# A change to a kernel

A Trainium2 kernel in raw Bass. Each change is traced through the code before it is run; then its result is given, and at the end why.

## The inputs

From the reference program:

~~~python
D_MODEL = 1024
BATCH = 1
SEQ = 1024
DEPTH = 1
DEC_BATCH = 8
DEC_SEQ = 8
PAST_LEN = 8192
PAGE_SIZE = 128
EPS = 1e-6
CONV_W = 4
LRU_WIDTH = D_MODEL
LRU_BLOCKS = 16
LRU_BLOCK = LRU_WIDTH // LRU_BLOCKS
LRU_C = 8.0
GLA_HEADS = 4
GLA_DK = D_MODEL // (2 * GLA_HEADS)
GLA_DV = D_MODEL // GLA_HEADS
GLA_RANK = 16
GLA_TAU = 16.0
GLA_CHUNK = 64
SSD_HEADS = 16
SSD_HEADDIM = D_MODEL // SSD_HEADS
SSD_WIDTH = SSD_HEADS * SSD_HEADDIM
SSD_GROUPS = 2
SSD_STATE = 64
SSD_CHUNK = 64
SSD_CONV_CH = SSD_WIDTH + 2 * SSD_GROUPS * SSD_STATE
MEM_TOKENS = 256
XA_HEADS = 4
XA_HD = D_MODEL // XA_HEADS
D_FF = 256 * (-(-(8 * D_MODEL) // (3 * 256)))
N_BRANCH = 3
IN_SIZES = (LRU_WIDTH, LRU_WIDTH,
            GLA_HEADS * GLA_DK, GLA_HEADS * GLA_DK, GLA_HEADS * GLA_DV, GLA_HEADS * GLA_DV, GLA_RANK,
            SSD_WIDTH, SSD_CONV_CH, SSD_HEADS,
            N_BRANCH * D_MODEL)
N_IN = sum(IN_SIZES)
kernel_name = 'hybrid_lru_gla_ssd_decoder_step'
~~~

The reference program's inputs, by name, type and shape:

~~~text
x_prompt: float32 [1, 1024, 1024]
x_sample: float32 [8, 8, 1024]
mem_prompt: float32 [1, 256, 1024]
state_lru_h: float32 [1, 8, 1024]
state_lru_conv: float32 [1, 8, 3, 1024]
state_gla_S: float32 [1, 8, 4, 128, 256]
state_ssd_h: float32 [1, 8, 16, 64, 64]
state_ssd_conv: float32 [1, 8, 3, 1280]
cache_mem_k: float32 [1, 8, 256, 4, 256]
cache_mem_v: float32 [1, 8, 256, 4, 256]
norm_mix: float32 [1, 1024]
w_in: float32 [1, 1024, 10528]
lru_conv_w: float32 [1, 4, 1024]
lru_conv_b: float32 [1, 1024]
lru_wa: float32 [1, 16, 64, 64]
lru_ba: float32 [1, 1024]
lru_wx: float32 [1, 16, 64, 64]
lru_bx: float32 [1, 1024]
lru_lambda: float32 [1, 1024]
w_lru_out: float32 [1, 1024, 1024]
gla_w_alpha: float32 [1, 16, 512]
gla_b_alpha: float32 [1, 512]
gla_norm: float32 [1, 256]
w_gla_out: float32 [1, 1024, 1024]
ssd_conv_w: float32 [1, 4, 1280]
ssd_conv_b: float32 [1, 1280]
ssd_dt_bias: float32 [1, 16]
ssd_a_log: float32 [1, 16]
ssd_d: float32 [1, 16]
ssd_norm: float32 [1, 1024]
w_ssd_out: float32 [1, 1024, 1024]
w_mix_out: float32 [1, 1024, 1024]
norm_xattn: float32 [1, 1024]
norm_mem: float32 [1, 1024]
w_xq: float32 [1, 1024, 1024]
w_xk: float32 [1, 1024, 1024]
w_xv: float32 [1, 1024, 1024]
w_xo: float32 [1, 1024, 1024]
norm_ffn: float32 [1, 1024]
w_ffn_gate: float32 [1, 1024, 2816]
w_ffn_up: float32 [1, 1024, 2816]
w_ffn_down: float32 [1, 2816, 1024]
norm_final: float32 [1024]
~~~

## The kernel

This version passes the check below. Parts that the changes do not touch are left out, as marked.

~~~python
from contextlib import ExitStack
import concourse.bass as bass
from concourse import mybir
F32 = mybir.dt.float32
F32R = mybir.dt.float32r
ALU = mybir.AluOpType
ACT = mybir.ActivationFunctionType
AX_X = mybir.AxisListType.X
P = 128
D = 1024
DT = D // P
LP = 1024
# ... lines 13 to 15 left out
T = LP + TS
TT = LP // P
GROUPS = [(0, 384), (384, 384), (768, 320)]
# ... lines 19 to 22 left out
SH, HD, NS = 16, 64, 64
# ... lines 24 to 31 left out
SLOTS = 3
GELU_C = 0.7978845608028654
C_LX, C_LG, C_Q, C_K, C_V, C_R, C_LOW = 0, 1024, 2048, 2560, 3072, 4096, 5120
C_Z, C_XBC, C_DT, C_GATE = 5136, 6160, 7440, 7456
R_CONV, R_H0, R_CW, R_CB, R_BA, R_BX, R_LAM = 0, 24, 32, 36, 37, 38, 39
R_NMIX, R_NX, R_NFFN, R_NFIN, R_NMEM, R_NSSD, R_GLA, NROW = 40, 41, 42, 43, 44, 45, 46, 47
Q_CONV, Q_CW, Q_CB, QROW = 0, 24, 28, 29
def plan():
    w, jobs = [], ["pk0", "pk1"]
    def banks(name, n=len(GROUPS)):
        jobs.extend(f"{name}:{g}" for g in range(n))
    def use(tiles, *names, n=len(GROUPS)):
        for name in names:
            banks(name, n)
        if len(tiles) == 2 and len(w) % SLOTS == SLOTS - 1:
            tiles = tiles[::-1]
        w.extend((*tile, f"{names[-1]}:{n - 1}") for tile in tiles)
    for c in range(TT + 1):
        banks(f"xt{c}", 2)
    def out_jobs(b, name):
        for t in range(DT):
            if b < 2 or t:
                use([("in", C_GATE + b * D + t * P)], f"og{b}_{t}")
            use([(name, t * P)], f"ob{b}_{t}")
    for t in range(DT):
        use([("in", C_LX + t * P)], f"lx{t}")
        use([("in", C_LG + t * P)], f"lg{t}")
        if t == 0:
# ... lines 60 to 67 stand in the diff
        banks(f"ga{h}")
        use([("in", C_Q + h * P)], f"gq{h}")
        use([("in", C_K + h * P)], f"gk{h}")
        for v in range(2):
            use([("in", C_R + h * DV + v * P)], f"gr{h}_{v}")
        use([("in", C_V + h * DV), ("in", C_V + h * DV + P)], f"gv{h}", n=5)
        banks(f"gt{h}")
        for c in range(TT + 1):
            banks(f"go{h}_{c}")
    out_jobs(1, "gla_out")
    jobs.append("dtt")
    for t in range(CT):
        use([("in", C_XBC + t * P)], f"sx{t}")
        if t:
            banks(f"st{t - 1}")
    for t in range(DT):
        use([("in", C_Z + t * P)], f"sz{t}")
        banks(f"zt{t - 1}" if t else "qt")
    banks(f"zt{DT - 1}")
    banks("ss0", 2)
    banks("ss1", 2)
    for q in range(2 * TT):
        banks(f"sy{q}")
# ... lines 91 to 100 left out
    use([("in", C_GATE + 2 * D)], "og2_0")
    out_jobs(2, "ssd_out")
    for t in range(DT):
        use([("mix", t * P)], f"mx{t}")
        if t in (4, 5):
            banks(f"mt{t - 4}", 2)
    for t in range(DT):
        use([("xk", t * P)], f"mk{t}", n=1)
# ... lines 109 to 112 left out
    for t in range(DT):
        use([("xv", t * P)], f"mv{t}", n=1)
# ... lines 115 to 119 left out
    for t in range(DT):
        use([("xq", t * P)], f"xq{t}")
# ... lines 122 to 129 left out
    for t in range(DT):
        use([("xo", t * P)], f"xo{t}")
    banks("fn")
    for c in range(FC + 1):
        for i in range(2 if c < FC else 0):
            use([("fg", (2 * c + i) * P)], f"fg{c}_{i}")
            use([("fu", (2 * c + i) * P)], f"fu{c}_{i}")
        for i in range(2 if c else 0):
            use([("fd", (c - 1, i))], *(f"fd{c - 1}_{t}" for t in range(4 * i, 4 * i + 4)))
# ... lines 139 to 141 left out
WLIST, JOBS = plan()
RING = 6
JOB = {name: n for n, name in enumerate(JOBS)}
STEP = {name: n + 1 for n, name in enumerate(("eps", "sc", "nb", "dt_raw", "dt_done", "h_zero", "dab", "cz"))}
STEP |= {name: n + 1 for n, name in enumerate(("lam_exp", "dt_exp", "yi", "mem_std"))}
FIRST_W = {}
for _n, _tile in enumerate(WLIST):
    FIRST_W.setdefault(_tile[:2], _n)
def build(nc, ins, outs):
    I, O = ins, outs
    ctx = ExitStack()
    with ctx:
# ... lines 154 to 158 left out
        arena = sb("arena", [P, (4 * DT * T) + SLOTS * DT * P + 8])
        def at(name, shape, dt, offset):
            return nc.alloc_sbuf_tensor_at(name, shape, dt, offset=base + offset)
        HALF = 4 * DT * T
        Hh = at("Hh", [P, DT, T], F32R, 0)
        Hl = at("Hl", [P, DT, T], F32R, HALF)
# ... lines 165 to 175 left out
        Wh = sb("Wh", [P, SLOTS, DT, P], F32R)
        Wr = at("Wr", [P, SLOTS, DT, P], F32, 4 * HALF)
        Wl = at("Wl", [P, SLOTS, DT, P], F32R, 4 * HALF)
# ... lines 179 to 199 left out
        def wk(i, n=WT, off=0):
            return WK[:, i * WT + off:i * WT + off + n]
# ... lines 202 to 258 left out
        merged = nc.dram_tensor("merged", (3, DT, P, T), F32, kind="Internal").ap()
        dt_scr = nc.dram_tensor("dt_scr", (SH, T), F32, kind="Internal").ap()
        x_scr = nc.dram_tensor("x_scr", ((TT + 1) * P, D), F32, kind="Internal").ap()
        z_scr = nc.dram_tensor("z_scr", ((TT + 1) * P, D), F32, kind="Internal").ap()
        ps_ready = [sem(f"ps_ready{i}") for i in range(RING)]
        ps_free = [sem(f"ps_free{i}") for i in range(RING)]
        w_loaded = [sem(f"w_loaded{i}") for i in range(SLOTS)]
# ... lines 266 to 276 left out
        NW = len(WLIST)
        def ready(eng, name):
            n = JOB[name]
            eng.wait_ge(ps_ready[n % RING], n // RING + 1)
        def read(eng, name):
            n = JOB[name]
            eng.wait_ge(ps_free[n % RING], n // RING + 1)
# ... lines 284 to 287 left out
        def branch_done(eng, b):
            if b == 0:
                eng.wait_ge(S("y_lo"), DT)
            elif b == 1:
# ... lines 292 to 298 left out
        def bank(name):
            return PS[:, JOB[name] % RING]
        def done(ins, name):
            ins.then_inc(ps_ready[JOB[name] % RING], 1)
        def freed(ins, name):
            ins.then_inc(ps_free[JOB[name] % RING], 1)
        n_stores = [0]
        sems = {}
        def S(name):
            if name not in sems:
                sems[name] = sem(name)
            return sems[name]
        def seqs(ap):
            return ap[:, LP:T].rearrange("p (b l) -> p b l", b=NB)
        def bc(ap, n):
            return ap.unsqueeze(2).broadcast_to([ap.shape[0], ap.shape[1], n])
        def mid(ap, n):
            return ap.unsqueeze(1).broadcast_to([ap.shape[0], n, ap.shape[1]])
        block = ctx.enter_context(nc.Block())
        @block.sync
        def _(sp):
            src = {"in": "w_in", "lru_out": "w_lru_out", "gla_out": "w_gla_out", "ssd_out": "w_ssd_out",
                   "mix": "w_mix_out", "xk": "w_xk", "xv": "w_xv", "xq": "w_xq", "xo": "w_xo",
                   "fg": "w_ffn_gate", "fu": "w_ffn_up"}
            for n, (kind, col, _) in enumerate(WLIST):
                if n >= SLOTS:
                    ready(sp, WLIST[n - SLOTS][2])
                if kind == "fd":
                    c, half = col
# ... lines 328 to 333 stand in the diff
        @block.gpsimd
        def _(pool):
            chain = [0]
            def link(ins):
                chain[0] += 1
                ins.then_inc(masks, 1)
                pool.wait_ge(masks, chain[0])
            def select(tile, compare, pattern, base, cm, fill=0.0):
                link(pool.affine_select(out=tile, in_=tile, pattern=pattern, compare_op=compare, fill=fill,
                                        base=base, channel_multiplier=cm))
            GE = ALU.is_ge
            link(pool.memset(ident[:], 0.0))
            select(ident[:], ALU.not_equal, [[-1, P]], 0, 1, 1.0)
            for tile in (ones, m_le, m_gt, m_ch, s_le, s_gt, seqcol, seqm):
                link(pool.memset(tile[:], 1.0))
            link(pool.memset(rmask, 1.0))
            select(m_le[:], GE, [[1, P]], 0, -1)
            select(m_gt[:], GE, [[-1, P]], -1, 1)
            select(m_ch[:], GE, [[1, P]], 0, -1)
            ch = m_ch[:].rearrange("p (a c) -> p a c", a=2)
            select(ch, GE, [[-GCH, 2], [0, GCH]], 0, 1)
            sl = s_le[:].rearrange("p (b c) -> p b c", b=NB)
            select(sl, GE, [[LS, NB], [1, LS]], 0, -1)
            select(sl, GE, [[-LS, NB], [0, LS]], 0, 1)
            sg = s_gt[:].rearrange("p (b c) -> p b c", b=NB)
            select(sg, GE, [[-LS, NB], [-1, LS]], -1, 1)
            select(sg, GE, [[LS, NB], [0, LS]], LS - 1, -1)
            select(seqcol[:], GE, [[-LS, NB]], 0, 1)
            select(seqcol[:], GE, [[LS, NB]], LS - 1, -1)
            select(seqm[:], GE, [[-LS, NB], [1, TS]], 0, 0)
            select(seqm[:], GE, [[LS, NB], [-1, TS]], LS - 1, 0)
            link(pool.memset(rmask[:, 0:LP].rearrange("p (a c) -> p a c", c=GCH)[:, :, 0:1], 0.0))
            link(pool.memset(seqs(rmask)[:, :, 0:1], 0.0))
            assert chain[0] == NMASK, chain[0]
            splits = [0]
# ... lines 369 to 374 stand in the diff
                    pool.tensor_tensor(Wl[:, n % SLOTS], Wr[:, n % SLOTS], Wh[:, n % SLOTS].bitcast(F32),
                                       ALU.subtract).then_inc(w_split, 1)
                splits[0] = max(splits[0], end)
            split_to(FIRST_W["in", C_Z + 7 * P] + 1 + SLOTS)
            def weight_x(q, part=None):
                c, g = divmod(q, 2)
                n = P if c < TT else TS
                dt = DTK[0:n, 0, c, :]
                x = pairs(wk(3)[0:n, g * 512:(g + 1) * 512])
                def per_head(ap):
                    ap = ap[0:n, 8 * g:8 * g + 8].rearrange("p (k a) -> p k a", a=2)
                    return ap.unsqueeze(3).broadcast_to([n, 4, 2, HD])
                if part != "skip":
                    pool.wait_ge(S(f"xs_in{g}"), 16 * (c + 1))
                    pool.wait_ge(S("wj"), c + 1)
                if part != "skip" and c < TT:
                    if q >= 2:
                        ready(pool, f"sy{q - 2}:0")
                    pool.tensor_tensor(XW(q).rearrange("p k (a d) -> p k a d", a=2), x, per_head(WJ(c)), ALU.mult)
                elif part != "skip":
                    dst = pairs(wk(5)[0:TS, g * 512:(g + 1) * 512])
                    pool.tensor_tensor(dst, x, per_head(WJ(c)), ALU.mult).then_inc(S("wx2"), 1)
                if part != "state":
# ... lines 398 to 415 left out
        def _(pe):
            def project_group(name, w, g, Rh, Rl, last=True):
                t0, n = GROUPS[g]
                free_bank(pe, f"{name}:{g}")
                for k in range(DT):
                    for i, (L, R) in enumerate(((Wh, Rh), (Wh, Rl), (Wl, Rh))):
                        mm = pe.matmul(bank(f"{name}:{g}")[:, 0:n], L[:, w % SLOTS, k, :], R[:, k, t0:t0 + n],
# ... lines 423 to 426 left out
            def project(name, w, Rh, Rl):
                pe.wait_ge(w_split, w + 1)
                for g in range(len(GROUPS)):
                    project_group(name, w, g, Rh, Rl)
            def project_by_tile(names, w, by_tile):
                pe.wait_ge(w_split, w + 2)
                for name in names:
                    for g in range(len(GROUPS)):
                        free_bank(pe, f"{name}:{g}")
                for k in range(DT):
                    pe.wait_ge(S(by_tile[0]), by_tile[1] + k + 1)
                    for j, name in enumerate(names):
                        for i, (L, R) in enumerate(((Wh, Hh), (Wh, Hl), (Wl, Hh))):
                            for g, (t0, n) in enumerate(GROUPS):
                                mm = pe.matmul(bank(f"{name}:{g}")[:, 0:n], L[:, (w + j) % SLOTS, k, :],
# ... lines 442 to 445 left out
            def project_tokens(name, w, Ah=Hh, Al=Hl):
                pe.wait_ge(w_split, w + 2)
                slots = slice(w % SLOTS, w % SLOTS + 2) if w % SLOTS < SLOTS - 1 else slice(0, SLOTS, SLOTS - 1)
                for c in range(TT + 1):
# ... lines 450 to 452 left out
                    for k in range(DT):
                        for i, (A, W) in enumerate(((Ah, Wh), (Al, Wh), (Ah, Wl))):
# ... lines 455 to 470 left out
            def fp32_all(name, lhsT, rhs):
                for g, (t0, n) in enumerate(GROUPS):
# ... lines 473 to 475 left out
            def out_jobs(b, kind):
                for t in range(DT):
                    if b < 2 or t:
                        project(f"og{b}_{t}", FIRST_W["in", C_GATE + b * D + t * P], Hh, Hl)
                    if t == 0:
                        branch_done(pe, b)
                    project(f"ob{b}_{t}", FIRST_W[kind, t * P], Yh, Yl)
# ... lines 483 to 488 left out
                mm = turn(bank("pk1")[:, k * QROW:(k + 1) * QROW], WK[0:QROW, WT + k * P:WT + (k + 1) * P], QROW)
            done(mm, "pk1")
            for c in range(TT + 1):
                n = P if c < TT else TS
                pe.wait_ge(S("x_scaled"), c + 1)
                for k in range(DT):
                    if k % 4 == 0:
                        free_bank(pe, f"xt{c}:{k // 4}")
                    mm = turn(bank(f"xt{c}:{k // 4}")[:, (k % 4) * P:(k % 4) * P + n],
                              wk(5 + c % 2)[0:n, k * P:(k + 1) * P], n)
                    if k % 4 == 3:
                        done(mm, f"xt{c}:{k // 4}")
            pe.wait_ge(w_split, 2)
            for g in range(len(GROUPS)):
                pe.wait_ge(S("h_lo"), min(3 * g + 3, TT + 1))
                for w, name in enumerate(("lx0", "lg0")):
                    project_group(name, w, g, Hh, Hl)
            for t in range(DT):
                if t:
                    project(f"lx{t}", FIRST_W["in", C_LX + t * P], Hh, Hl)
                    project(f"lg{t}", FIRST_W["in", C_LG + t * P], Hh, Hl)
                if t == 0:
                    pe.wait_ge(S("wax"), 64)
# ... lines 512 to 519 stand in the diff
                    free_bank(pe, f"lt:{k // 4}")
                mm = turn(bank(f"lt:{k // 4}")[0:36, (k % 4) * P:(k % 4 + 1) * P], CB[:, k, :], P)
                if k % 4 == 3:
                    done(mm, f"lt:{k // 4}")
            out_jobs(0, "lru_out")
            V = WK[:, 6 * WT:8 * WT].rearrange("p (c v) -> p c v", c=TT + 1)
            KEt = wk(1).rearrange("p (c d) -> p c d", c=TT + 1)
            QT, KT = wk(0)[:, 0:T], wk(4)[:, 0:T]
            def log_gates(h):
                read(pe, "low:2")
                pe.wait_ge(S(f"wal{h % 2}"), 16 * (h // 2 + 1))
                fp32_all(f"ga{h}", CB[0:16].rearrange("p k c -> p (k c)")[:, h % 2 * P:h % 2 * P + P], wk(3)[0:16])
            log_gates(0)
            for h in range(GH):
                A = [YA[:, i] for i in (2 * h, 2 * h + 1, DT + 2 * h, DT + 2 * h + 1)]
                project(f"gq{h}", FIRST_W["in", C_Q + h * P], Hh, Hl)
                project(f"gk{h}", FIRST_W["in", C_K + h * P], Hh, Hl)
                for v in range(2):
                    project(f"gr{h}_{v}", FIRST_W["in", C_R + h * DV + v * P], Hh, Hl)
                wv = min(FIRST_W["in", C_V + h * DV], FIRST_W["in", C_V + h * DV + P])
                project_tokens(f"gv{h}", wv)
                pe.wait_ge(S("ke"), h + 1)
                turn_tile(f"gt{h}", A[0])
                att = lambda c: A[1][:, c % 2 * P:c % 2 * P + P]
# ... lines 544 to 599 left out
                        pe.matmul(bank(f"{name}:0")[0:n, 0:DV], att(c)[0:n, 0:n], V[0:n, c, :], start=True, stop=False,
                                  skip_group_check=True)
                        pe.wait_ge(S("kem"), h + 1)
                        for b in range(NB):
                            e = h * 24 + 16 + b
                            pe.wait_ge(S("s_upd"), e - 1)
                            mm = pe.matmul(PM[:, 0, 0:256] if b % 2 == 0 else bank(f"{name}:2")[:, 0:256], KEm[:, b, :],
                                           V[0:TS, c, :], start=True, stop=True)
                            if b < NB - 1:
                                mm.then_inc(S("ds"), 1)
                            else:
                                done(mm, f"{name}:2")
                            gla_state_in(pe, h, b)
                            mm = pe.matmul(bank(f"{name}:0")[0:n, 0:DV], QZ[:, b, :], Sb(b), start=False,
                                           stop=(b == NB - 1), skip_group_check=True)
                            if b < NB - 1:
                                mm.then_inc(S("sb_int"), 1)
                    done(mm, f"{name}:0")
                    if c:
                        turn_o(c - 1)
                if h + 1 < GH:
                    log_gates(h + 1)
                turn_o(TT)
# ... lines 623 to 629 stand in the diff
                mm = turn(bank("dtt")[0:n, c * SH:(c + 1) * SH], wk(6)[0:SH, c * P:c * P + n], SH)
            done(mm, "dtt")
            for t in range(CT):
                project(f"sx{t}", FIRST_W["in", C_XBC + t * P], Hh, Hl)
                if t:
                    pe.wait_ge(S("s_act"), t)
                    turn_tile(f"st{t - 1}", wk(4) if t - 1 < DT else bT)
            for t in range(DT + 1):
                if t < DT:
                    project(f"sz{t}", FIRST_W["in", C_Z + t * P], Hh, Hl)
                if t:
                    read(pe, f"sz{t - 1}:2")
                    turn_tile(f"zt{t - 1}", wk(3 + (t - 1) % 2))
                else:
                    pe.wait_ge(S("sconv"), CT)
                    for k in range(CT):
                        if k % 4 == 0:
                            free_bank(pe, f"qt:{k // 4}")
                        mm = turn(bank(f"qt:{k // 4}")[0:27, (k % 4) * P:(k % 4 + 1) * P], CQ[:, k, :], P)
                        if k % 4 == 3 or k == CT - 1:
                            done(mm, f"qt:{k // 4}")
            def sums(c):
                n = P if c < TT else TS
# ... lines 653 to 774 left out
            project("og2_0", FIRST_W["in", C_GATE + 2 * D], Hh, Hl)
# ... lines 776 to 778 left out
            def sum_up(i, name):
                for g, (t0, n) in enumerate(GROUPS):
# ... lines 781 to 793 left out
            def project_memory(name, w):
# ... lines 795 to 797 left out
                for k in range(DT):
                    for i, (L, R) in enumerate(((Wh, MNh), (Wh, MNl), (Wl, MNh))):
                        mm = pe.matmul(bank(name)[:, 0:M], L[:, w % SLOTS, k, :], R[:, k, :],
# ... lines 801 to 809 left out
            for t in range(DT):
                name, w = f"mx{t}", FIRST_W["mix", t * P]
                pe.wait_ge(w_split, w + 1)
                if t == 0:
                    for g in range(3):
                        free_bank(pe, f"mx0:{g}")
                    for k in range(DT):
                        pe.wait_ge(S("mi_lo"), k + 1)
                        for i, (L, R) in enumerate(((Wh, Hh), (Wh, Hl), (Wl, Hh))):
                            for g, (t0, n) in enumerate(GROUPS):
                                pe.matmul(bank(f"mx0:{g}")[:, 0:n], L[:, w % SLOTS, k, :], R[:, k, t0:t0 + n],
                                          start=(k == 0 and i == 0), stop=False, skip_group_check=True)
                for g in range(3):
                    if t:
                        project_group(name, w, g, Hh, Hl, last=False)
# ... lines 825 to 834 left out
            for t in range(DT):
                project_memory(f"mk{t}", FIRST_W["xk", t * P])
# ... lines 837 to 840 left out
            for t in range(DT):
                if t == 4:
                    read(pe, "vt0:1")
                project_memory(f"mv{t}", FIRST_W["xv", t * P])
# ... lines 845 to 849 left out
            project_by_tile(("xq0", "xq1"), FIRST_W["xq", 0], ("nrm_lo", 0))
            for t in range(2, DT):
                project(f"xq{t}", FIRST_W["xq", t * P], Hh, Hl)
# ... lines 853 to 949 left out
            for t in range(DT):
                project(f"xo{t}", FIRST_W["xo", t * P], Hh, Hl)
            sum_up(1, "fn")
            for c in range(FC + 1):
                if c < FC:
                    if c == 0:
                        project_by_tile(("fg0_0", "fu0_0"), FIRST_W["fg", 0], ("nrm_lo", DT))
                    for i in range(1 if c == 0 else 0, 2):
                        for kind in ("fg", "fu"):
                            project(f"{kind}{c}_{i}", FIRST_W[kind, (2 * c + i) * P], Hh, Hl)
                if c:
                    e = c - 1
                    pe.wait_ge(S("f_lo"), 2 * c)
                    for t in range(DT):
                        name = f"fd{e}_{t}"
                        w = FIRST_W["fd", (e, t // 4)]
                        pe.wait_ge(w_split, w + 1)
                        for g, (t0, n) in enumerate(GROUPS):
                            free_bank(pe, f"{name}:{g}")
                            for k in range(2):
                                for i, (L, R) in enumerate(((Wh, Fh), (Wh, Fl), (Wl, Fh))):
                                    lhsT = L[:, w % SLOTS].rearrange("p (k a) m -> p k (a m)", k=2)[:, k, t % 4 * P:(t % 4 + 1) * P]
# ... lines 972 to 991 left out
        def _(act):
# ... lines 993 to 999 left out
            def all_groups(name, dst, func, bias=0.0, scale=1.0):
                for g, (t0, n) in enumerate(GROUPS):
# ... lines 1002 to 1004 left out
                for g in range(len(GROUPS)):
# ... lines 1006 to 1009 left out
            def out_jobs(b):
# ... lines 1011 to 1038 left out
                for k in range(DT):
# ... lines 1040 to 1043 left out
                    act.activation(Hh[:, k], MI(k), ACT.Copy).then_inc(S("mi_hi"), 1)
# ... lines 1045 to 1048 left out
            for row, name, n in ((R_CW, "lru_conv_w", CW), (R_CB, "lru_conv_b", 1), (R_BA, "lru_ba", 1),
# ... lines 1050 to 1052 left out
                src = I[name][0] if n > 1 else I[name]
                act.dma_start(wk(0)[row:row + n, 0:D], src).then_inc(packs, 16)
            act.dma_start(wk(0)[R_NFIN:R_NFIN + 1, 0:D], I["norm_final"].unsqueeze(0)).then_inc(packs, 16)
            act.dma_start(wk(0)[R_CONV:R_CONV + NB * HIST, 0:D],
                          I["state_lru_conv"][0].rearrange("b k f -> (b k) f")).then_inc(packs, 16)
            act.dma_start(wk(0)[R_H0:R_H0 + NB, 0:D], I["state_lru_h"][0]).then_inc(packs, 16)
            act.dma_start(wk(0)[R_GLA:R_GLA + 1, 0:GH * DK], I["gla_b_alpha"]).then_inc(packs, 16)
            act.dma_start(wk(0)[R_GLA:R_GLA + 1, GH * DK:GH * DK + DV], I["gla_norm"]).then_inc(packs, 16)
            pq = WK[:, WT:WT + SCC]
            act.dma_start(pq[Q_CONV:Q_CONV + NB * HIST],
                          I["state_ssd_conv"][0].rearrange("b k f -> (b k) f")).then_inc(packs, 16)
            act.dma_start(pq[Q_CW:Q_CW + CW], I["ssd_conv_w"][0]).then_inc(packs, 16)
            act.dma_start(pq[Q_CB:Q_CB + 1], I["ssd_conv_b"]).then_inc(packs, 16)
            for i, name in enumerate(("lru_wa", "lru_wx")):
                blocks = I[name][0].rearrange("(t two) i j -> two i t j", two=2)
# ... lines 1068 to 1070 left out
            def load_x(c):
# ... lines 1072 to 1074 left out
                x = I["x_prompt"][0, c * P:c * P + n] if c < TT else I["x_sample"].rearrange("b l f -> (b l) f")
# ... lines 1076 to 1078 left out
            def split_x(c):
# ... lines 1080 to 1082 left out
                act.activation(Hh[:, :, c * P:c * P + n],
                               wk(7)[:, 0:DT * n].rearrange("p (k t) -> p k t", k=DT), ACT.Copy).then_inc(S("h_hi"), 1)
# ... lines 1085 to 1110 left out
            for t in range(DT):
# ... lines 1112 to 1116 left out
                for g, (t0, n) in enumerate(GROUPS):
                    np_ = min(n, LP - t0)
                    ready(act, f"{name}:{g}")
                    ins = act.activation(xin_p[:, HIST + t0:HIST + t0 + np_], bank(f"{name}:{g}")[:, 0:np_], ACT.Copy)
                    if g < 2:
                        freed(ins, f"{name}:{g}")
                ins = act.activation(xin_s[:, :, HIST:], bank(f"{name}:2")[:, LP - 768:T - 768]
                                     .rearrange("p (b l) -> p b l", b=NB), ACT.Copy)
                freed(ins, f"{name}:2")
                if t:
                    act.wait_ge(S("y_lo"), t)
                all_groups(f"lg{t}", wk(5), ACT.Copy)
                act.activation(wk(6)[:, 0:T], wk(5)[:, 0:T], ACT.Square).then_inc(S("g_sq"), 1)
                if t == 0:
                    act.wait_ge(S("dve_step"), STEP["sc"])
                all_groups(f"lr{t}", wk(2), ACT.Tanh, bias=SC[:, t, 1:2], scale=0.5)
                link(act.activation(wk(3)[:, 0:T], wk(2)[:, 0:T], ACT.Tanh, bias=SC[:, t, 0:1], scale=SC[:, t, 0:1]))
                act.activation(wk(2)[:, 0:T], wk(2)[:, 0:T], ACT.Exp, bias=NSC[:, t:t + 1],
                               scale=NSC[:, t:t + 1]).then_inc(S("a"), 1)
                all_groups(f"li{t}", wk(4), ACT.Tanh, bias=SC[:, t, 2:3], scale=0.5)
                act.wait_ge(S("g_inner"), t + 1)
                act.activation(wk(6)[:, 0:T], wk(6)[:, 0:T], ACT.Tanh, scale=GELU_C).then_inc(S("g_tanh"), 1)
                act.wait_ge(S("u_var"), t + 1)
                act.activation(wk(3)[:, 0:T], wk(3)[:, 0:T], ACT.Sqrt, scale=0.25).then_inc(S("u_mult"), 1)
# ... lines 1141 to 1153 stand in the diff
            for a in range(2):
                read(act, f"lt:{a}")
            store(O["p_lru_conv"][0, 0], wk(2)[0:3, 0:D])
            store(O["s_lru_conv"][0].rearrange("b k f -> (b k) f"), wk(2)[3:27, 0:D])
            store(O["p_lru_h"][0:1, 0, :], wk(2)[27:28, 0:D])
            store(O["s_lru_h"][0], wk(2)[28:36, 0:D])
            def load_alpha(h):
                if h >= 2:
                    ready(act, f"ga{h - 2}:2")
                act.dma_start(CB[0:16].rearrange("p k c -> p (k c)")[:, h % 2 * P:h % 2 * P + P],
                              I["gla_w_alpha"][0, :, h * P:(h + 1) * P]).then_inc(S(f"wal{h % 2}"), 16)
            load_alpha(0)
            load_alpha(1)
            out_jobs(0)
            for t in range(DT - 2, DT):
                sum_stored(act, 0, t)
            act.wait_ge(S("m_new"), DT)
            V = WK[:, 6 * WT:8 * WT].rearrange("p (c v) -> p c v", c=TT + 1)
            KEt = wk(1).rearrange("p (c d) -> p c d", c=TT + 1)
            RS = [wk(2)[:, 0:T], wk(5)[:, 0:T]]
            act.wait_ge(S("dt_put"), 16)
            for h in range(GH):
                A = [YA[:, i] for i in (2 * h, 2 * h + 1, DT + 2 * h, DT + 2 * h + 1)]
                on = lambda c: A[1][:, 256 + c % 2 * DV:256 + (c % 2 + 1) * DV]
# ... lines 1178 to 1182 left out
                for g, (t0, n) in enumerate(GROUPS):
# ... lines 1184 to 1199 left out
                for v in range(2):
                    for g, (t0, n) in enumerate(GROUPS):
# ... lines 1202 to 1205 left out
                for b in range(3):
                    act.dma_start(Sb(b), I["state_gla_S"][0, b, h]).then_inc(S(f"sb_in{b}"), 16)
                for a in range(5):
                    name = f"gv{h}:{a}"
                    ready(act, name)
                    if a < 4:
                        ins = act.activation(V[:, 2 * a:2 * a + 2].rearrange("p c v -> p (c v)"), bank(name), ACT.Copy)
                    else:
                        ins = act.activation(V[0:TS, 8], bank(name)[0:TS, 0:DV], ACT.Copy)
                    freed(ins, name)
                for a in range(3):
                    name = f"gt{h}:{a}"
                    ready(act, name)
                    if a < 2:
                        ins = act.activation(KEt[:, 4 * a:4 * a + 4].rearrange("p c d -> p (c d)"), bank(name), ACT.Copy)
                    else:
                        ins = act.activation(KEt[0:TS, 8], bank(name)[0:TS, 0:P], ACT.Copy)
# ... lines 1223 to 1225 left out
                for c in range(TT + 1):
# ... lines 1227 to 1229 left out
                    if c == TT:
                        act.wait_ge(S("s_upd"), h * 24 + 16)
                        act.dma_start(O["p_gla_S"][0, 0, h], St(0)).then_inc(S("gs_put"), 16)
                        for b in range(NB):
                            act.wait_ge(S("s_upd"), h * 24 + 17 + b)
                            act.dma_start(O["s_gla_S"][0, b, h], So(b)).then_inc(S(f"sb_put{b % 2}"), 16)
                            if b + 3 < NB:
                                act.wait_ge(S("sb_int"), h * 7 + b + 1)
                                act.dma_start(Sb(b), I["state_gla_S"][0, b + 3, h]).then_inc(S(f"sb_in{b % 3}"), 16)
# ... lines 1239 to 1248 left out
                for v in range(2):
                    act.activation(Yh[:, 2 * h + v], RS[v], ACT.Copy).then_inc(S("gy_hi"), 1)
            branch_done(act, 1)
            act.dma_start(wk(6)[0:SH, 0:T], dt_scr).then_inc(S("dt_in"), 16)
            act.dma_start(DTB, I["ssd_dt_bias"].broadcast_to([P, SH])).then_inc(S("dt_in"), 16)
            act.dma_start(ALOG, I["ssd_a_log"].broadcast_to([P, SH])).then_inc(S("dt_in"), 16)
            act.dma_start(DBC, I["ssd_d"].broadcast_to([P, SH])).then_inc(S("dt_in"), 16)
# ... lines 1256 to 1270 left out
            def copy_turned(name, dst, scale=1.0):
                for a in range(3):
                    ready(act, f"{name}:{a}")
                    if a < 2:
                        ins = act.activation(dst[:, 4 * a:4 * a + 4].rearrange("p c n -> p (c n)"), bank(f"{name}:{a}"),
                                             ACT.Copy, scale=scale)
                    else:
                        ins = act.activation(dst[0:TS, 8], bank(f"{name}:2")[0:TS, 0:P], ACT.Copy, scale=scale)
# ... lines 1279 to 1294 left out
            for t in range(CT):
# ... lines 1296 to 1298 left out
                for g, (t0, n) in enumerate(GROUPS):
                    np_ = min(n, LP - t0)
                    ready(act, f"{name}:{g}")
                    ins = act.activation(xin_p[:, HIST + t0:HIST + t0 + np_], bank(f"{name}:{g}")[:, 0:np_], ACT.Copy)
                    if g < 2:
                        freed(ins, f"{name}:{g}")
                freed(act.activation(xin_s[:, :, HIST:], bank(f"{name}:2")[:, LP - 768:T - 768]
                                     .rearrange("p (b l) -> p b l", b=NB), ACT.Copy), f"{name}:2")
# ... lines 1307 to 1318 left out
            for t in range(DT):
# ... lines 1320 to 1322 left out
                for g, (t0, n) in enumerate(GROUPS):
# ... lines 1324 to 1331 left out
                freed(act.activation(tails[0][:, 0:512], bank("qt:0")[0:27], ACT.Copy), "qt:0")
                ready(act, "qt:1")
                act.activation(tails[0][:, 512:768], bank("qt:1")[0:27, 0:256], ACT.Copy)
                freed(act.activation(tails[1][:, 0:256], bank("qt:1")[0:27, 256:512], ACT.Copy), "qt:1")
                ready(act, "qt:2")
                freed(act.activation(tails[1][:, 256:512], bank("qt:2")[0:27, 0:256], ACT.Copy), "qt:2")
# ... lines 1338 to 1357 left out
            def state_in(b):
                src = I["state_ssd_h"][0, b].rearrange("(g k h) p n -> g (h p) k n", g=2, k=4)
# ... lines 1360 to 1388 left out
            def hi_y(q):
# ... lines 1390 to 1392 left out
                for k in range(4):
                    ins = act.activation(Yh[:, 4 * g + k, c * P:c * P + n], PM[:, 1, k * P:k * P + n], ACT.Copy,
# ... lines 1395 to 1418 left out
            freed(act.activation(wk(2, 512), bank("po"), ACT.Copy), "po")
# ... lines 1420 to 1423 left out
            def copy_state(b):
# ... lines 1425 to 1431 left out
                freed(act.activation(wk(1, 512, b % 2 * 512), bank(name), ACT.Copy), name)
            act.wait_ge(stored, 16 * n_stores[0])
            act.wait_ge(S("dve_step"), STEP["cz"])
            for b in range(NB + 1):
                if b < NB:
                    copy_state(b)
                if b:
# ... lines 1439 to 1442 left out
                    freed(act.activation(SO[(b - 1) % 2], bank(name), ACT.Copy), name)
# ... lines 1444 to 1446 left out
            act.activation(YI[0][0:TS], PM[0:TS, 0, :], ACT.Copy)
            act.activation(YI[1][0:TS], PM[0:TS, 1, :], ACT.Copy).then_inc(S("act_step"), 1)
# ... lines 1449 to 1459 left out
            def load_xt(t):
                cols = slice(t * P, (t + 1) * P)
                act.dma_start(XT[:, t % 2, 0:TT], I["x_prompt"][0, :, cols].rearrange("(c p) f -> p c f", p=P))\
                    .then_inc(S(f"xt_in{t % 2}"), 16)
                act.dma_start(XT[0:TS, t % 2, TT], I["x_sample"].rearrange("b l f -> (b l) f")[:, cols])\
# ... lines 1465 to 1468 left out
            act.dma_start(MV, I["mem_prompt"][0].rearrange("(m p) f -> p m f", p=P)).then_inc(S("mem_in"), 16)
            def square(i, k):
# ... lines 1471 to 1475 left out
                for t0, n in GROUPS:
                    act.activation(wk(4 + k % 2)[:, t0:t0 + n], X[:, k, t0:t0 + n], ACT.Square).then_inc(S("nrm_sq"), 1)
            def roots(name):
                for g, (t0, n) in enumerate(GROUPS):
# ... lines 1480 to 1482 left out
            def mem_hi(i):
                read(act, f"mt{i}:0")
                read(act, f"mt{i}:1")
                act.activation(MNh[:, :, i * P:(i + 1) * P], wk(7, D).rearrange("p (k m) -> p k m", k=DT), ACT.Copy)\
                    .then_inc(S("mem_hi"), 1)
            for t in range(DT):
                all_groups(f"mx{t}", X[:, t], ACT.Copy)
# ... lines 1490 to 1500 left out
            def hi_weights(n):
                act.wait_ge(w_loaded[n % SLOTS], 16 * (n // SLOTS + 1))
                act.wait_ge(w_hi, n)
                act.activation(Wh[:, n % SLOTS], Wr[:, n % SLOTS], ACT.Copy).then_inc(w_hi, 1)
            def copy_turned_kv(name, dst):
                for m in range(2):
                    ready(act, f"{name}:{m}")
                    freed(act.activation(dst[:, m], bank(f"{name}:{m}"), ACT.Copy), f"{name}:{m}")
            w0 = FIRST_W["xk", 0]
            for t in range(SLOTS):
                hi_weights(w0 + t)
            for t in range(2 * DT):
# ... lines 1513 to 1518 left out
                freed(act.activation(dst, bank(name)[:, 0:M], ACT.Copy), name)
                if t + SLOTS < 2 * DT:
                    hi_weights(w0 + t + SLOTS)
# ... lines 1522 to 1539 left out
            for t in range(DT):
                all_groups(f"xq{t}", Q[:, t], ACT.Copy)
# ... lines 1542 to 1554 left out
            def turned_probs(c):
# ... lines 1556 to 1559 left out
                for a in range(2):
                    ready(act, f"{name}:{a}")
                    freed(act.activation(PrT(c)[:, 4 * a:4 * a + 4, 0:n],
                                         bank(f"{name}:{a}").rearrange("p (k t) -> p k t", k=4)[:, :, 0:n], ACT.Copy),
                          f"{name}:{a}")
            def outputs(c):
                n = P if c < TT else TS
                name = f"xv{c}" if c < TT else "xw"
                for a in range(2):
                    ready(act, f"{name}:{a}")
                    act.activation(Hh[:, 4 * a:4 * a + 4, c * P:c * P + n],
                                   bank(f"{name}:{a}").rearrange("p (k t) -> p k t", k=4)[:, :, 0:n], ACT.Copy)\
                        .then_inc(S("xo_hi"), 1)
            def load_kv(b, which):
                act.dma_start(KVb[b % 2], I[f"cache_mem_{which}"][0, b].rearrange("(m p) h d -> p m (h d)", p=P))\
# ... lines 1575 to 1583 left out
            for s in range(4 * NB):
# ... lines 1585 to 1587 left out
                act.activation(KTb[:, s % 4 * 2:s % 4 * 2 + 2].rearrange("p k m -> p (k m)"), PM[:, s % 2, :], ACT.Copy)\
# ... lines 1589 to 1598 left out
            for a in range(2):
                ready(act, f"{name}:{a}")
                freed(act.activation(wk(6)[0:TS, 512 * a:512 * a + 512], bank(f"{name}:{a}")[0:TS], ACT.Copy), f"{name}:{a}")
# ... lines 1602 to 1607 left out
            for k in range(DT):
                act.wait_ge(S("nrm_t"), k + 1)
                act.activation(Hh[:, k], wk(4 + k % 2)[:, 0:T], ACT.Copy).then_inc(S("nrm_hi"), 1)
            for c in range(FC):
                for i in range(2):
# ... lines 1613 to 1616 left out
                    for g, (t0, n) in enumerate(GROUPS):
# ... lines 1618 to 1624 left out
                    act.activation(Fh[:, c % 2, i], wk(q % 4)[:, 0:T], ACT.Copy).then_inc(S("f_hi"), 1)
# ... lines 1626 to 1634 left out
            for c in range(TT + 1):
# ... lines 1636 to 1639 left out
                for a in range(2):
                    ready(act, f"{name}:{a}")
                    freed(act.activation(wk(c % 2)[0:n, 512 * a:512 * a + 512], bank(f"{name}:{a}")[0:n], ACT.Copy,
# ... lines 1643 to 1651 left out
        def _(dve):
# ... lines 1653 to 1660 left out
            def lo_sum(k):
                dve.wait_ge(S("mi_hi"), k + 1)
                dve.tensor_tensor(Hl[:, k], MI(k), Hh[:, k].bitcast(F32), SUB).then_inc(S("mi_lo"), 1)
            def out_jobs(b):
                for t in range(DT):
# ... lines 1666 to 1669 left out
                    for g, (t0, n) in enumerate(GROUPS):
# ... lines 1671 to 1703 left out
            def lo_x(c):
                n = P if c < TT else TS
                dve.wait_ge(S("h_hi"), c + 1)
                dve.tensor_tensor(Hl[:, :, c * P:c * P + n], wk(7)[:, 0:DT * n].rearrange("p (k t) -> p k t", k=DT),
                                  Hh[:, :, c * P:c * P + n].bitcast(F32), SUB).then_inc(S("h_lo"), 1)
# ... lines 1709 to 1751 left out
            for t in range(DT):
# ... lines 1753 to 1780 left out
                ins = dve.tensor_tensor(Yl[:, t], G, Yh[:, t].bitcast(F32), SUB)
# ... lines 1782 to 1791 left out
            for h in range(GH):
# ... lines 1793 to 1804 left out
                for src, dst, size in ((A[1][:, 0:LP], A[0][:, 0:LP], GCH), (A[1][:, LP:T], A[0][:, LP:T], LS)):
                    s3 = chunks(src, size)
                    ins = dve.tensor_tensor(chunks(dst, size), s3[:, :, size - 1:size]
# ... lines 1808 to 1812 left out
                for g, (t0, n) in enumerate(GROUPS):
# ... lines 1814 to 1819 left out
                for g, (t0, n) in enumerate(GROUPS):
# ... lines 1821 to 1829 left out
                for v in range(2):
                    for g, (t0, n) in enumerate(GROUPS):
# ... lines 1832 to 1867 left out
                    else:
                        for b in range(NB):
                            gla_state_in(dve, h, b)
                            if h * NB + b >= 2:
                                dve.wait_ge(S(f"sb_put{b % 2}"), 16 * (h * 4 + b // 2))
                            if b < NB - 1:
                                dve.wait_ge(S("ds"), h * 15 + TT + b + 1)
                            else:
                                ready(dve, f"{name}:2")
                            update(24 * h + 16 + b, PM[:, 0, 0:256] if b % 2 == 0 else bank(f"{name}:2")[:, 0:256], b)
                    dve.wait_ge(S("g_std"), q + 1)
                    st = ST[0:n, 24 + q % 2:25 + q % 2]
                    ins = dve.reciprocal(st, st)
                    freed(ins, f"{name}:2")
                    read(dve, f"{name}:2")
                    freed(dve.tensor_scalar(on(c)[0:n], bank(f"{name}:0")[0:n, 0:DV], st, None, MUL), f"{name}:0")
                    if c:
                        gate_o(c - 1)
                gate_o(TT)
                for v in range(2):
                    dve.wait_ge(S("gy_hi"), 2 * h + v + 1)
                    ins = dve.tensor_tensor(Yl[:, 2 * h + v], RS[v], Yh[:, 2 * h + v].bitcast(F32), SUB)
                ins.then_inc(S("gy_lo"), 1)
# ... lines 1891 to 1897 stand in the diff
            freed(dve.tensor_tensor(DTK[0:TS, 0, TT, :], turned[0:TS, TT, :], DTB[0:TS], ADD), "dtt")
            read(dve, "dtt")
            dve.memset(DTK[:, 1], 0.0).then_inc(S("dve_step"), 1)
            dve.wait_ge(S("dve_step"), STEP["dt_raw"])
            dve.wait_ge(S("act_step"), STEP["dt_exp"])
            tl = [wk(7, 144, 288 + 144 * i) for i in range(5)]
            atanh_of(tl[0], tl[2], tl[3], tl[4])
            dt = DTK[:, 0].rearrange("p c h -> p (c h)")
            link(stt(dt, tl[2], 2.0, tl[1], MUL, ADD))
            link(dve.tensor_scalar(tl[2], dt, -1.0, None, MUL))
            dve.tensor_tensor(DTK[:, 1], tl[2].rearrange("p (c h) -> p c h", c=TT + 1), mid(ALOG, TT + 1), MUL)\
                .then_inc(S("dve_step"), 1)
            dve.wait_ge(S("dve_step"), STEP["dt_done"])
            xin = wk(3)
            xin_p = xin[:, 0:HIST + LP]
            xin_s = xin[:, HIST + LP:HIST + LP + NB * (HIST + LS)].rearrange("p (b c) -> p b c", b=NB)
            b_tok = wk(2).rearrange("p (c n) -> p c n", c=TT + 1)
            b_tok = wk(2).rearrange("p (c n) -> p c n", c=TT + 1)
            link(dve.memset(xin_p[:, 0:HIST], 0.0))
            for t in range(CT):
                for g in range(3):
                    read(dve, f"sx{t}:{g}")
                if 1 <= t <= DT:
# ... lines 1921 to 1931 left out
            for t in range(DT):
                zt = wk(3 + t % 2)
                for g, (t0, n) in enumerate(GROUPS):
# ... lines 1935 to 1942 left out
            def tile_sums(c):
# ... lines 1944 to 1947 left out
                for g in range(2):
                    ins = dve.tensor_tensor(CBM[0:n, g * P:g * P + n], PM[0:n, 0, 160 + g * P:160 + g * P + n], le[:], MUL)
# ... lines 1950 to 1967 left out
            def outputs(q):
# ... lines 1969 to 1991 left out
                ins = dve.tensor_tensor(y, y, wk(3)[0:n, g * 512:(g + 1) * 512], ADD)
# ... lines 1993 to 2067 left out
            def add_square(i, k):
# ... lines 2069 to 2074 left out
                for g, (t0, n) in enumerate(GROUPS):
# ... lines 2076 to 2078 left out
            def inverses(name):
                for g, (t0, n) in enumerate(GROUPS):
# ... lines 2081 to 2107 left out
            for k in range(DT):
# ... lines 2109 to 2112 left out
                link(dve.tensor_copy(Hh[:, k], dst))
                dve.tensor_tensor(Hl[:, k], dst, Hh[:, k].bitcast(F32), SUB).then_inc(S("nrm_lo"), 1)
# ... lines 2115 to 2133 left out
            def outputs(c):
                n = P if c < TT else TS
                name = f"xv{c}" if c < TT else "xw"
                for a in range(2):
                    cols = slice(c * P, c * P + n)
                    dve.wait_ge(S("xo_hi"), 2 * c + a + 1)
                    freed(dve.tensor_tensor(Hl[:, 4 * a:4 * a + 4, cols],
                                            bank(f"{name}:{a}").rearrange("p (k t) -> p k t", k=4)[:, :, 0:n],
                                            Hh[:, 4 * a:4 * a + 4, cols].bitcast(F32), SUB), f"{name}:{a}")
# ... lines 2143 to 2165 left out
            def add_to_x(name, t):
                for g, (t0, n) in enumerate(GROUPS):
# ... lines 2168 to 2176 left out
            for k in range(DT + 1):
# ... lines 2178 to 2182 left out
                if k:
                    dve.wait_ge(S("nrm_hi"), k)
                    dve.tensor_tensor(Hl[:, k - 1], wk(4 + (k - 1) % 2)[:, 0:T], Hh[:, k - 1].bitcast(F32), SUB)\
# ... lines 2186 to 2189 left out
            for c in range(FC + 1):
                for i in range(2 if c < FC else 0):
                    q = 2 * c + i
                    h = wk(q % 4)[:, 0:T]
                    for g, (t0, n) in enumerate(GROUPS):
# ... lines 2195 to 2197 left out
                    for g, (t0, n) in enumerate(GROUPS):
# ... lines 2199 to 2223 left out
_INS = ["x_prompt", "x_sample", "mem_prompt", "state_lru_h", "state_lru_conv", "state_gla_S", "state_ssd_h",
        "state_ssd_conv", "cache_mem_k", "cache_mem_v", "norm_mix", "w_in", "lru_conv_w", "lru_conv_b", "lru_wa",
# ... lines 2226 to 2229 left out
def kernel(**inputs):
# ... lines 2231 to 2235 left out
    ins = {name: nc.dram_tensor(f"in_{name}", arrays[f"in_{name}"].shape, F32, kind="ExternalInput").ap()
           for name in _INS}
    outs = {name: nc.dram_tensor(f"out_{name}", shape, F32, kind="ExternalOutput").ap() for name, shape in _OUTS}
# ... lines 2239 to 2241 left out
~~~

## The check

Each version is built for the chip and then run in the instruction-level simulator with its race detector on. The run must end, and the outputs must be finite and agree with the reference within bounds. A version can fail by a data race, a semaphore race, a deadlock, NaN or inf, wrong values, a read of memory that it has not written, or a refusal by the build. The simulator fills memory that was never written with NaN and refuses most reads of bytes that still belong to an earlier tile.

## Change 1, to the kernel above

~~~diff
--- before.py
+++ after.py
@@ -60,8 +60,7 @@
             jobs[-6:] = [f"{name}:{g}" for g in range(3) for name in ("lx0", "lg0")]
         banks(f"lr{t}")
         banks(f"li{t}")
-    use([("in", C_LOW)], "low")
-    use([("in", C_DT)], "dt")
+    use([("lowdt", C_LOW)], "low")
     banks("lt", 2)
     out_jobs(0, "lru_out")
     for h in range(GH):
@@ -328,6 +327,11 @@
                     tile = I["w_ffn_down"][0, 2 * c * P:(2 * c + 2) * P, half * 512:half * 512 + 512]
                     dst = Wr[:, n % SLOTS].rearrange("p (k a) m -> p k (a m)", k=2)
                     sp.dma_start(dst, tile.rearrange("(k p) m -> p k m", p=P)).then_inc(w_loaded[n % SLOTS], 16)
+                elif kind == "lowdt":
+                    for i, start in enumerate((C_LOW, C_DT)):
+                        tile = I["w_in"][0, :, start:start + 32]
+                        ins = sp.dma_start(Wr[:, n % SLOTS, :, 32 * i:32 * i + 32], tile.rearrange("(k p) m -> p k m", p=P))
+                        ins.then_inc(w_loaded[n % SLOTS] if i else S("dt_in"), 16)
                 else:
                     tile = I[src[kind]][0, :, col:col + P]
                     sp.dma_start(Wr[:, n % SLOTS], tile.rearrange("(k p) m -> p k m", p=P)).then_inc(w_loaded[n % SLOTS], 16)
@@ -369,6 +373,8 @@
             def split_to(end):
                 for n in range(splits[0], min(end, NW)):
                     pool.wait_ge(w_loaded[n % SLOTS], 16 * (n // SLOTS + 1))
+                    if WLIST[n][0] == "lowdt":
+                        pool.wait_ge(S("dt_in"), 16)
                     if WLIST[n][0] not in ("xk", "xv"):
                         pool.tensor_copy(Wh[:, n % SLOTS], Wr[:, n % SLOTS]).then_inc(w_hi, 1)
                     pool.wait_ge(w_hi, n + 1)
@@ -512,8 +518,7 @@
                 pe.wait_ge(S("conv"), t + 1)
                 fp32_all(f"lr{t}", YA[:, DT + t, 0:P], wk(1))
                 fp32_all(f"li{t}", YA[:, DT + t, P:2 * P], wk(1))
-            project("low", FIRST_W["in", C_LOW], Hh, Hl)
-            project("dt", FIRST_W["in", C_DT], Hh, Hl)
+            project("low", FIRST_W["lowdt", C_LOW], Hh, Hl)
             pe.wait_ge(S("cb"), DT)
             for k in range(DT):
                 if k % 4 == 0:
@@ -623,7 +628,7 @@
             out_jobs(1, "gla_out")
             bT, cT = wk(0), wk(1)
             b_tok = wk(2).rearrange("p (c n) -> p c n", c=TT + 1)
-            pe.wait_ge(S("dt_in"), 64)
+            pe.wait_ge(S("dt_in"), 80)
             free_bank(pe, "dtt")
             for c in range(TT + 1):
                 n = P if c < TT else TS
@@ -1141,13 +1146,13 @@
                 act.wait_ge(S("y"), t + 1)
                 act.activation(Yh[:, t], wk(5)[:, 0:T], ACT.Copy).then_inc(S("y_hi"), 1)
             branch_done(act, 0)
-            for name, i in (("low", 3), ("dt", 7)):
-                for g, (t0, n) in enumerate(GROUPS):
-                    ready(act, f"{name}:{g}")
-                    freed(act.activation(wk(i)[0:16, t0:t0 + n], bank(f"{name}:{g}")[0:16, 0:n], ACT.Copy), f"{name}:{g}")
+            for g, (t0, n) in enumerate(GROUPS):
+                ready(act, f"low:{g}")
+                act.activation(wk(3)[0:16, t0:t0 + n], bank(f"low:{g}")[0:16, 0:n], ACT.Copy)
+                freed(act.activation(wk(7)[32:48, t0:t0 + n], bank(f"low:{g}")[32:48, 0:n], ACT.Copy), f"low:{g}")
             for g in range(3):
-                read(act, f"dt:{g}")
-            act.dma_start(dt_scr, wk(7)[0:16, 0:T]).then_inc(S("dt_put"), 16)
+                read(act, f"low:{g}")
+            act.dma_start(dt_scr, wk(7)[32:48, 0:T]).then_inc(S("dt_put"), 16)
             for a in range(2):
                 ready(act, f"lt:{a}")
                 freed(act.activation(wk(2)[0:36, 512 * a:512 * a + 512], bank(f"lt:{a}")[0:36], ACT.Copy), f"lt:{a}")
@@ -1891,7 +1896,7 @@
                 dve.wait_ge(S("gy_lo"), h + 1)
             out_jobs(1)
             link(dve.memset(DTK, 0.0))
-            dve.wait_ge(S("dt_in"), 64)
+            dve.wait_ge(S("dt_in"), 80)
             ready(dve, "dtt")
             turned = bank("dtt")[:, 0:144].rearrange("p (c h) -> p c h", c=TT + 1)
             dve.tensor_tensor(DTK[:, 0, 0:TT, :], turned[:, 0:TT, :], mid(DTB, TT), ADD)
~~~

### Trace

1. Hunks in order.
   - Plan: the weight tiles `low` and `dt` become one tile `("lowdt", C_LOW)`. One entry leaves `WLIST` and jobs `dt:0..2` leave `JOBS`.
   - sync: two 32-column DMAs go into `Wr[:, slot, :, 0:64]`. The first increments `dt_in`, the second `w_loaded`.
   - gpsimd: an extra `pool.wait_ge(S("dt_in"), 16)`.
   - PE: one `project("low", ...)` instead of two.
   - PE: the `dt_in` wait goes from 64 to 80.
   - ACT: `low:g` is read at partitions 0:16 into `wk(3)` and at 32:48 into `wk(7)`; the store to `dt_scr` takes `wk(7)[32:48]`.
   - DVE: the `dt_in` wait goes from 64 to 80.

2. Index of the tile. Eight trips of `lx`, `lg` give n = 0..15, so `lowdt` is n = 16, slot 16 % 3 = 1, and every later tile moves down one. Before loading it, sync runs `ready(sp, WLIST[13][2])`; n = 13 is lg6, so the PE has finished with slot 1. Its wait on the pool is 16·(16//3+1) = 96. Slot 1 has carried n = 1, 4, 7, 10, 13, which is 80, and the second DMA brings it to 96. The first DMA adds nothing to `w_loaded`, so the count is exact.

3. Do both DMAs land before the split? The wait of 96 counts only i = 1. The Trainium skill's DMA page says that two DMAs are not ordered by their queue and that only the full 16 shows that the data landed. The pool also executes `pool.wait_ge(S("dt_in"), 16)`, and the i = 0 DMA is the increment that must supply it. The question is whether other increments can meet that wait early.

4. The other increments of `dt_in` on the printed lines are four ACT DMAs (`dt_scr`, `DTB`, `ALOG`, `DBC`), issued after `branch_done(act, 1)`. Earlier in the ACT stream stands `ready(act, "low:0")`. That needs the PE matmuls of `low`, which need `pe.wait_ge(w_split, 17)`, which comes from the pool after its `dt_in` wait. So no ACT increment can precede the pool's wait. The final value is 16 + 4·16 = 80, as both changed waits say. At 80 every DMA has contributed its full 16.

5. A `dt_in` wait in the omitted ACT lines 1256 to 1270 cannot be seen. The printed DVE stream waits for 80 before it issues the `dt_raw` step, and the printed PE wait precedes the `dtt` transposes.

6. Columns 64:127 of the slot are not loaded for n = 16. `pool.tensor_copy(Wh[...], Wr[...])` reads all 128 columns. Is that unwritten memory? `Wr` and `Wl` share one offset, `4 * HALF`, so these bytes hold the low part of n = 13, written by the pool's own subtract. They are finite. Both names are standing allocations over the same bytes; nothing is released between them. The split of stale data gives finite `Wh` and `Wl`.

7. Is that read ordered with the write? The subtract of n = 13 increments `w_split` to 14. The PE waits for 14 before lg6, and its completion lets sync load n = 16, whose `w_loaded` the pool awaits. The chain closes, also between Q7 cores. The stale columns only affect output partitions 64:127 of `low`, since each stationary column makes one output partition. No printed reader takes partitions above 47.

8. Source bounds and contents. `C_LOW` 5120:5152 and `C_DT` 7440:7472 lie inside the input width 7456 + 3072 = 10528. Tile columns 0:16 are the rank-16 low weights and columns 32:48 the sixteen dt weights; 16:32 and 48:64 are neighbouring real weights, unused. Source `[p, k, 32]` and destination `[p, 8, 32]` agree in shape. Partition is the leading dim of the destination, as the skill's DMA rules require.

9. ACT operands. PSUM `[32:48]` and SBUF `[32:48]` both begin on a quadrant boundary and cover 16 partitions; the dtype is fp32 and the free sizes are 384, 384, 320. Each `low:g` bank is freed once, on the second activation. The first activation has no increment of its own. Does `read(pe, "low:2")` cover the write of `wk(3)`? The skill's PSUM page calls the ScalarE queue strict FIFO, and the increment is on a later ACT instruction. The LRU convolution copy in the passing code has the same shape: the group-2 `xin_p` copy carries nothing and the following `xin_s` copy frees the bank. The bank is therefore not rewritten under a reader.

10. Store of `wk(7)[32:48]`. The three `read(act, f"low:{g}")` waits require each freeing activation to have completed, and those activations are exactly the writers of `wk(7)[32:48]`. The DMA source is complete over `0:T` (384+384+320 = 1088). The destination `dt_scr` is (16, T). Reuse of `wk(7)` by `V` is behind `act.wait_ge(S("dt_put"), 16)`. Earlier users of the strip are closed by `branch_done(act, 0)`, which waits for `y_lo` = 8; a shift of rows inside the strip changes nothing there.

11. Ring and deadlock. Removing three jobs moves later jobs by three banks mod 6. All printed uses go through `JOB`, as in `bank`, `done`, `freed`, `ready` and `read`. The PE issues low (3 banks), lt (2), then og0_0, in the plan's order. ACT frees low and lt before its own `out_jobs(0)`, and its prior `branch_done` depends only on LRU work already ahead of `low`. No cycle appears.

12. Weight parity. Pairs reverse when `len(w) % 3 == 2`. `project_tokens` takes `min` of the two indices and, for w % 3 == 2, slots 0 and 2. Reversal puts the first tile in slot 0, so the column order holds under the shift. `project_by_tile` uses `(w + j) % SLOTS`. The pool's bound is symbolic, through `FIRST_W`.

13. Weighing: the riskiest new access is the pool's read of a slot filled by two separately signalled DMAs, with half its columns stale. It is closed by the pair of waits on `w_loaded` and `dt_in`, and by nobody reading partitions 64:127. No fault follows from the printed lines; omitted waits on `dt_in` or omitted uses of the old names remain the residual risk. The forecast is that the version passes.

Verdict before the run: it passes the check (chance of passing: 85 in 100).

### Result

The version read memory that it had not written, or went out of bounds.

~~~text
RuntimeError: Attempt to read data for sbuf tensor Wr_62 (id: 21) accessed memory that's potentially conflicting with
  - Wl_63 (line 160, 
~~~

## Trying a fix

The message names a read of `Wr_62` (id: 21) that meets bytes of `Wl_63`; line 160 belongs to `Wl_63` and is the allocation inside `at`. The text is cut after it. `Wr` and `Wl` share offset `4 * HALF`. For n = 13 the pool's subtract writes all 128 columns of slot 1 as `Wl`. For n = 16 the two DMAs, through `Wr[:, n % SLOTS, :, 32 * i:32 * i + 32]`, take over only columns 0 to 63. The pool then copies the whole slot from `Wr`, so columns 64 to 127 still belong to `Wl`. Finite stale values do not excuse that. A repair must give every column read as `Wr` a `Wr` write first. Widening the second load to 96 columns does so in the new branch and leaves the split, the matmuls and partitions 32:48 alone.

~~~diff
--- before.py
+++ after.py
@@ -330,6 +330,6 @@
                 elif kind == "lowdt":
                     for i, start in enumerate((C_LOW, C_DT)):
-                        tile = I["w_in"][0, :, start:start + 32]
-                        ins = sp.dma_start(Wr[:, n % SLOTS, :, 32 * i:32 * i + 32], tile.rearrange("(k p) m -> p k m", p=P))
+                        tile = I["w_in"][0, :, start:start + 32 + 64 * i]
+                        ins = sp.dma_start(Wr[:, n % SLOTS, :, 32 * i:32 + 96 * i], tile.rearrange("(k p) m -> p k m", p=P))
                         ins.then_inc(w_loaded[n % SLOTS] if i else S("dt_in"), 16)
                 else:
~~~

The loads now fill columns 0:32 and 32:128, disjoint and together the whole slot, before both pool waits pass. The second source ends at 7440 + 96 = 7536, inside 10528, and its extra columns reach only unread output partitions. No count, bank or space total moves. The remaining risk is what the stopped run hid: a left-out wait on `dt_in` still expecting 64, or the shifted ring and slots in left-out lines. Passing is likely. Chance of passing: 85 in 100.

The patched version passed the check.

The pass confirms that writing all 128 columns under `Wr` removes the refused read, and that the `dt_in` total of 80 and the shifted ring hold in the left-out lines too, as far as the check sees. The patched version was not run on a chip. It cures the fault and adds no wait. One weight tile still serves both projections; the cost is 64 more loaded columns, which the split and the matmuls read but whose output partitions no printed line reads. No other printed load fills part of a slot.

## Why change 1 failed

Most reads must find their bytes last written under the name that they read. The rule comes from the check, which refuses bytes that still belong to an earlier tile, and two tensors placed at one offset fall under it without any release.

Before the change, the `low` and `dt` loads each took `col:col + P` into the whole of `Wr[:, n % SLOTS]`, so every column was taken back before the copy.

On a chip the bytes would be stale low parts, ordered by the waits, and would reach only output rows 64:127, which no printed line reads. By the code, only the checker objects (not run).

The trace in hindsight. Step 6 went wrong. It found the exact place, "Columns 64:127 of the slot are not loaded for n = 16", and the overlay, then closed it with "Both names are standing allocations over the same bytes; nothing is released between them." That assumed that ownership changes only at a release. The stated check and the printed offsets showed the opposite before the run.

Step 7's ordering argument answers a race, not ownership, and step 13 repeats the false closure. The count in step 2 holds. The bounds in step 8 were taken for 32 columns; in the patched version the second source is 96 wide and ends at 7536, still inside 10528.

To carry over. When a load is narrowed on a buffer that shares bytes with another named tensor, check that every column a later full-width read takes was last written under the name being read, since finite and ordered stale bytes still fail this check.
